# A change to a kernel

A Trainium2 kernel in raw Bass. Each change is traced through the code before it is run; then its result is given, and at the end why.

## The inputs

From the reference program:

~~~python
D_MODEL = 2048
BATCH = 1
SEQ = 256
DEPTH = 1
CONV_CH = 1024
CONV_K = 31
N_HEADS = 8
QK_NOPE = 128
QK_ROPE = 64
V_HEAD = 128
QK_HEAD = QK_NOPE + QK_ROPE
Q_LORA = 768
KV_LORA = 512
ATTN_CH = N_HEADS * V_HEAD
MIX_WIDTH = CONV_CH + ATTN_CH
IN_COLS = 2 * CONV_CH + Q_LORA + KV_LORA + QK_ROPE
ROPE_THETA = 10000.0
Q_BLOCK = 128
D_FF = ((8 * D_MODEL // 3 + 255) // 256) * 256
EPS = 1e-6
POOL_WIDTH = D_MODEL // 2
POOL_WINDOWS = (2, 4, 8, 16)
POOL_GROUP = POOL_WIDTH // len(POOL_WINDOWS)
LRU_WIDTH = D_MODEL // 2
LRU_HEADS = 8
LRU_HEAD_DIM = LRU_WIDTH // LRU_HEADS
CONV_WIDTH = 4
LRU_C = 8.0
MIX_WIDTH_2 = POOL_WIDTH + LRU_WIDTH
IN_PROJ_WIDTH = POOL_WIDTH + 2 * LRU_WIDTH
PEER_HEADS = 8
PEER_N_KEYS = 128
PEER_N_EXPERTS = PEER_N_KEYS * PEER_N_KEYS
PEER_D_KEY = 256
PEER_HALF = PEER_D_KEY // 2
PEER_TOPK = 16
PEER_CHUNK = 128
_drawn_inputs = setup_inputs
def setup_inputs(seed=0):
    out = dict(first_inputs(seed))
    for name, value in second_inputs(seed + 1).items():
        if name != "x":
            out[name + "_2"] = value
    return out
def setup_inputs(seed=0):
    import zlib
    import numpy as np
    out = dict(_drawn_inputs(seed))
    spreads = {}
    factors = {'conv_ln_b': 3.154,
     'norm1_g_2': 3.928,
     'pool_b_2': 7.617,
     'pool_scale_2': 18.987,
     'conv_b_2': 12.506,
     'gate_a_b_2': 64.0,
     'gate_x_b_2': 50.406,
     'norm2_g_2': 30.272,
     'norm_f_g_2': 7.851}
    for name, (base, spread) in spreads.items():
        noise = np.random.default_rng([zlib.crc32(name.encode()), seed]).standard_normal(out[name].shape)
        drawn = base * np.exp(spread * noise) if base else spread * noise
        out[name] = __import__('jax').numpy.asarray(drawn.astype(out[name].dtype))
    for name, factor in factors.items():
        out[name] = (out[name] * factor).astype(out[name].dtype)
    return out
~~~

## The kernel

This version passes the check below. Parts that the changes do not touch are left out, as marked.

~~~python
from contextlib import ExitStack
import numpy as np
import concourse.bass as bass
from concourse import mybir
ALU = mybir.AluOpType
ACT = mybir.ActivationFunctionType
AX = mybir.AxisListType
F32 = mybir.dt.float32
F32R = mybir.dt.float32r
I32 = mybir.dt.int32
U32 = mybir.dt.uint32
P = 128
S = 256
TT = S // P
D = 2048
DT = D // P
# ... lines 17 to 35 left out
NKEY = 128
TOPK = 16
HSLOTS = TT * TOPK
# ... lines 39 to 41 left out
DENSE = 1024
GATHERED = D - DENSE
EARLY = 87
ADDED_ROWS = 101
PRODUCTS = TT * HROWS
def row_order():
    products = [("u", t, n, k) for t in range(TT) for n in range(PH) for k in range(TOPK)]
    sums = [("v", t, n, k) for t in range(TT) for n in range(PH) for k in range(TOPK)]
    order, taken, first = [], 0, 2 * TOPK
    for j, what in enumerate(products):
# ... lines 52 to 56 left out
def row_user(table, t, n, k):
    if table == "u":
        return "dot"
    return "add" if t * HROWS + n * TOPK + k < ADDED_ROWS else "sum"
ROW_ORDER = row_order()
ROW_AT = {what: j for j, what in enumerate(ROW_ORDER)}
SCATTERED = ROW_AT["u", 1, 0, 8]
LATER = PRODUCTS + EARLY
ADDED_END = PRODUCTS + ADDED_ROWS
# ... lines 66 to 78 stand in the diff
            turn = (j - base) % len(ring) if ring else 0
            kept = [b for b in [*ring[turn:], *ring[:turn]] if b not in ROWS_LEFT.get(j, ())]
            ring, base = [*ROWS_AT[j], *kept], j
        b = ring[(j - base) % len(ring)]
        signal = ROWS_SIGNAL[b]
        uses[signal] = uses.get(signal, 0) + 1
        user = row_user(*what)
        count[user] = count.get(user, 0) + 1
        plan.append((b, uses[signal], count[user], before.get(b, before.get(ROWS_FROM.get(b)))))
        before[b] = (user, count[user])
    return plan
# ... lines 90 to 97 stand in the diff
def group_after(u, first):
    g, rest = divmod(u - first, 3)
    return g if rest == 0 and 0 <= g < GROUPS else None
RING = 4
TILE_HOMES = RING + 1
HIGHS = 3
UNIT = 2048
KU = 8
# ... lines 106 to 108 left out
def unit_plan():
    seq = [("in1", 26, True), ("kraw", 1, False), ("ukv", HEADS // 2, False), ("uq", HEADS, False), ("out1", 16, True)]
    for j, (_, n) in enumerate(CHUNKS):
# ... lines 112 to 131 left out
NI = {name: n for n, (name, _) in enumerate(NORMS)}
# ... lines 133 to 154 left out
def build(nc, A, out):
    PC, NPARAM = param_columns()
    with ExitStack() as ctx:
# ... lines 158 to 162 left out
        for name, words in (("raw", RING * UNIT), ("whi", 4 * 1024), ("wlo", 4 * 1024), ("xhi", DT * S), ("xlo", DT * S),
                            ("res", DT * S), ("tmp", DT * S), ("mix", DT * S), ("arena", 10240), ("rest", 4736), ("spare", 960)):
            place[name] = at
            at += words * 4
        def sb(name, region, start, shape, dt=F32):
            return nc.alloc_sbuf_tensor_at(name, shape, dt, offset=place[region] + 4 * start)
        raw = sb("raw", "raw", 0, [P, RING, UNIT])
# ... lines 170 to 172 left out
        xhi, xlo = x_split[:, :, 0, :], x_split[:, :, 1, :]
        res = sb("res", "res", 0, [P, DT, S])
# ... lines 175 to 207 left out
        conv_a = sb("conv_a", "arena", 0, [P, CT, S])
        conv_u = sb("conv_u", "arena", 2048, [P, CT, CPAD + S])
        q_lat = sb("q_lat", "arena", 4336, [P, QLT, S])
        kv_lat = sb("kv_lat", "arena", 5872, [P, KVT, S])
        k_raw = sb("k_raw", "arena", 6896, [P, S])
        sig = sb("sig", "arena", 7152, [P, 2, 2, S])
        sq_ln = sb("sq_ln", "arena", 2048, [P, CT, S])
        rot = sb("rot", "arena", 7152, [P, HEADS // 2, S])
        mean_b = sb("mean_b", "arena", 8176, [P, S])
        angle = sb("angle", "arena", 8432, [P, S])
        cosT = sb("cosT", "arena", 8688, [P, S])
        sinT = sb("sinT", "arena", 8944, [P, S])
        k_pe = sb("k_pe", "arena", 9200, [P, S])
        q_nope = sb("q_nope", "wlo", 2048, [P, HEADS, S])
        q_pe = sb("q_pe", "whi", 3072, [P, HEADS // 2, S])
        k_nope = sb("k_nope", "xlo", 0, [P, HEADS, S])
        v_tok = sb("v_tok", "xlo", 2048, [P, TT, HEADS * VH])
        h_split = sb("h_split", "arena", 0, [P, HCH, 2, S], F32R)
        hhi, hlo = h_split[:, :, 0, :], h_split[:, :, 1, :]
        silu = sb("silu", "arena", 2 * HCH * S, [P, 2, S])
        hid = sb("hid", "arena", 2 * HCH * S + 2 * S, [P, 2, S])
        LPAD = LCONV - 1
        p_u = sb("p_u", "arena", 0, [P, 8, WMAX + S])
        l_x = sb("l_x", "arena", 2176, [P, 8, LPAD + S])
        l_i = sb("l_i", "arena", 2176, [P, 8, S])
        l_gelu = sb("l_gelu", "arena", 4248, [P, 8, S])
        l_xc = sb("l_xc", "arena", 6296, [P, 8, S])
        win = sb("win", "arena", 8344, [P, WMAX + S])
        win2 = sb("win2", "arena", 8616, [P, WMAX + S])
        edge = sb("edge", "arena", 8888, [P, len(POOL_WINDOWS), WMAX])
# ... lines 238 to 240 left out
        acc = sb("acc", "arena", 0, [P, TT, D])
        keysT = sb("keysT", "tmp", 0, [P, 2 * PH, NKEY])
        gain_d = sb("gain_d", "arena", TT * D + 2 * PH * NKEY, [P, D])
        W0 = UNIT0["out2"] + 16
        ring = [("raw", (W0 + m) % RING * UNIT) for m in range(4)]
        homes = [("res", 0), ("res", D), ("tmp", D), ("arena", 2 * D), ("arena", 4 * D), ring[0]]
        homes += [("whi", 0), ("whi", D), ("wlo", 0), ("xlo", 0), ("xlo", D), ("wlo", D), ring[1]]
# ... lines 248 to 253 stand in the diff
        hot_homes = [("arena", 4 * D), ("arena", 4 * D + 2 * GROUP * NKEY), ("rest", sq_r_at)]
        hot_a = [sb(f"hot_a{m}", region, start, [P, GROUP, NKEY]) for m, (region, start) in enumerate(hot_homes)]
        hot_b = [sb(f"hot_b{m}", region, start + GROUP * NKEY, [P, GROUP, NKEY]) for m, (region, start) in enumerate(hot_homes)]
        HOTS = len(hot_homes)
        spread_all = sb("spread_all", "raw", 0, [P, TT, 5 * 16 * S])
# ... lines 259 to 264 stand in the diff
        v_hi = [sb(f"v_hi{m}", region, start, [P, DENSE], F32R) for m, (region, start) in enumerate(high_homes)]
# ... lines 266 to 273 stand in the diff
        wq = [sb(f"wq{m}", region, start, [P, KU, 2, P]) for m, (region, start) in enumerate(wq_homes)]
        qh = sq_r
        sc = [sb(f"sc{t}", "xhi", t * 2 * PH * NKEY, [P, PH, 2, NKEY]) for t in range(TT)]
        work = sb("work", "spare", 0, [P, 2, NKEY])
        cand = sb("cand", "spare", 256, [P, TOPK * TOPK])
        cand2 = sb("cand2", "spare", 512, [P, TOPK * TOPK])
        pick = sb("pick", "spare", 256, [P, 2, TOPK, TOPK])
        top_v = sb("top_v", "spare", 768, [P, 2, TOPK])
# ... lines 282 to 291 left out
        def parts(pair):
            v = pl_all[:, pair * 1024:(pair + 1) * 1024].rearrange("p (f h s) -> p f h s", f=2, h=2)
# ... lines 294 to 296 left out
        x_in = [sem(f"x_in{c}") for c in range(4)]
# ... lines 298 to 301 left out
        par_in = sem("par_in")
# ... lines 303 to 399 left out
        row_signal = [sem(f"row_full{n}") for n in range(18)]
        row_full = [row_signal[ROWS_SIGNAL[n]] for n in range(ROWS_ALL)]
        dot_done = sem("dot_done")
        row_added = sem("row_added")
        row_summed = sem("row_summed")
        turned_done = sem("turned_done")
        turned_ready = sem("turned_ready")
        hot_ready = sem("hot_ready")
# ... lines 408 to 413 stand in the diff
        dense_done = sem("dense_done")
# ... lines 415 to 421 stand in the diff
        fin_sq = sem("fin_sq")
        fin_inv = sem("fin_inv")
        fin_rstd = sem("fin_rstd")
        fin_out = sem("fin_out")
        gated, GATED = prob_ready, HEADS
        squared, SQUARED = s_ready, HEADS
        scan_in, SCAN_IN = s_max, HEADS
        stored = sem("stored")
# ... lines 430 to 435 left out
        def tile_landed(m):
            n = m % TILE_HOMES
            earlier = max(LOADS[u] for u in range(len(LOADS)) if u % RING == n) if n < RING else 1
            return 16 * (earlier + m // TILE_HOMES + 1)
        def sq_count(n, t4):
            return sum(8 if m in WIDE else -(-k // 4) for m, k in NORMS[:n]) + t4 + 1
        def tiles_before(n):
            return sum(k for m, k in NORMS[:n] if m not in LATE)
# ... lines 444 to 449 left out
        def plain(unit, *shape):
            n = int(np.prod(shape))
            v = raw[:, unit % RING, 0:n]
# ... lines 453 to 461 left out
        def _(sp):
            for c in range(4):
                if c == 2:
                    sp.dma_start(par[:], A["par"]).then_inc(par_in, 16)
                sp.dma_start(res[:, 4 * c:4 * c + 4, :], A["x"][:, 4 * c:4 * c + 4, :]).then_inc(x_in[c], 16)
            def slot_free(unit, i=None, step=0):
                if unit < RING:
                    return
                split, count = FREE[unit - RING]
                s = w_lo if split else plain_used
                if i is None:
                    sp.wait_ge(s, count)
                else:
                    sp.wait_ge(s, i * step + (count - step))
            def split_unit(unit, src, k=KU):
                dst = raw[:, unit % RING, 0:k * CG].rearrange("p (k c) -> p k c", k=k)
                sp.dma_start(dst, src).then_inc(slot_full[unit % RING], 16)
# ... lines 479 to 484 left out
            def groups(unit, n, parts, halves_first=False):
# ... lines 486 to 490 left out
                with sp.Fori(1, n) as i:
                    for j, (w, cols, step, k0, k) in enumerate(parts):
# ... lines 493 to 497 left out
            for u in range(UNIT0["kraw"] + 1):
                slot_free(u)
                sp.dma_start(raw[:, u % RING, :], A["w_in"][u]).then_inc(slot_full[u % RING], 16)
                if u == 3:
                    sp.dma_start(angle[:].bitcast(I32), A["positions"].broadcast_to([P, S])).then_inc(pos_in, 16)
            for n in range(HEADS // 2):
# ... lines 504 to 506 left out
                sp.dma_start(plain(u, KVT, c), block_of(A["w_ukv"], 0, KVT, n * c, c)).then_inc(slot_full[u % RING], 16)
            for m in range(HEADS):
# ... lines 509 to 511 left out
                for a in range(2):
                    for at, c, m in ((a * NOPE, 0, NOPE), (2 * NOPE + a * ROPE, NOPE, ROPE)):
                        src = block_of(A["w_uq"], half * QLT // 2, QLT // 2, (2 * n + a) * QK + c, m)
                        sp.dma_start(w[:, :, at:at + m], src).then_inc(slot_full[u % RING], 16)
            groups(UNIT0["out1"], 4, [(A["w_out"], j * CG, 2 * CG, 0, KU) for j in range(2)], True)
            for j, (t0, n) in enumerate(CHUNKS):
                groups(UNIT0[f"gu{j}"], n // 2, [(A[w], t0 * P, CG, 0, KU) for w in ("w_gate", "w_up")], j == 0)
                groups(UNIT0[f"down{j}"], 4, [(A["w_down"], a * CG, 2 * CG, t0, n // 2) for a in range(2)])
            for m in range(4):
                u = UNIT0["in2a"] + m
                slot_free(u)
                split_unit(u, block_of(A["w_in_2"], m // 2 * KU, KU, IN2_COLS[m % 2]))
            for n in range(2, 8):
                group(UNIT0["in2a"] + 2 * n, A["w_in_2"], IN2_COLS[n])
            for n, w in enumerate(("gate_a_w_2", "gate_x_w_2")):
                u = UNIT0["gates"] + n
                slot_free(u)
                sp.dma_start(plain(u, 8, P), A[w][0].rearrange("h p c -> p h c")).then_inc(slot_full[u % RING], 16)
            for n in range(8, 12):
                if n == 11:
                    u = UNIT0["pool"]
                    slot_free(u)
                    sp.dma_start(plain(u, 4, 2, 2 * P), A["pool_w_2"][0].rearrange("g (k p) c -> p g k c", p=P))\
                        .then_inc(slot_full[u % RING], 16)
                group(in2_unit(n), A["w_in_2"], IN2_COLS[n])
            groups(UNIT0["out2"], 4, [(A["w_out_2"], j * CG, 2 * CG, 0, KU) for j in range(2)])
            sp.wait_ge(lru_y, 8)
            sp.dma_start(gain_d[:], A["norm2_g_2"].broadcast_to([P, D])).then_inc(zgain_in, 16)
            sp.wait_ge(pool_done, 4)
            sp.dma_start(keysT[:], A["peer_keys_2"]).then_inc(keys_in, 16)
            for m in range(15):
                if 3 <= m < 7:
                    slot_free(W0 + m - 3)
                elif m == 7:
                    sp.wait_ge(piece_used, PIECE0["out2"] + 32)
                elif m >= 13:
                    sp.wait_ge(wq_used, 3)
                sp.dma_start(wq[m][:].rearrange("p k f c -> p (k f c)"), A["peer_wq_2"][m]).then_inc(wq_in[m], 16)
# ... lines 550 to 564 stand in the diff
                    sp.dma_start(out[0, t * P:(t + 1) * P, q * 512:(q + 1) * 512], acc[:, t, q * 512:(q + 1) * 512])\
                        .then_inc(stored, 16)
            sp.wait_ge(stored, 4 * 16 * TT)
        @block.gpsimd
        def _(pool):
            steps = [0]
            def link(ins):
                steps[0] += 1
# ... lines 573 to 597 left out
            pool.wait_ge(par_in, 16)
            pool.wait_ge(x_in[2], 16)
            nc.gpsimd.tensor_tensor(mix[:, 8:12, :], res[:, 8:12, :],
# ... lines 601 to 617 left out
            for m, name in enumerate(ADDED):
# ... lines 619 to 645 left out
            low = 0
            for j, (table, t, n, k) in enumerate(ROW_ORDER):
# ... lines 648 to 650 left out
                b, _, _, before = ROW_PLAN[j]
# ... lines 652 to 659 left out
                if before:
                    user, count = before
                    pool.wait_ge(used_by[user], count)
# ... lines 663 to 669 left out
        def _(pe):
# ... lines 671 to 868 left out
            def pair(n, between):
# ... lines 870 to 994 left out
            def token_rows(t):
                pe.wait_ge(norm_inv, NI["n2"] + 1)
                for m in range(4 * t, 4 * t + 4):
# ... lines 998 to 1005 left out
                    for f in range(4):
                        last = nc.tensor.transpose(bank[:, f * P:(f + 1) * P],
                                                   res[:, f4 * 4 + f, t * P:(t + 1) * P], ident[:])
# ... lines 1009 to 1014 left out
            for t in range(TT):
# ... lines 1016 to 1029 left out
            def add_row(t, n, k):
# ... lines 1031 to 1033 left out
                for c, width in ((1024, 512), (1536, 512)):
                    last = mm(pl_all[:, c:c + width], diag[:, (at - 1) % 4, :], row[b][:, c - DENSE:c - DENSE + width],
                              start=at == 1, stop=at == ADDED_ROWS, skip_group_check=True)
                last.then_inc(row_added, 1)
            def turn(t):
# ... lines 1039 to 1041 left out
                for m, src in enumerate((choice[:, t, 0, :], choice[:, t, 1, :], dots[:, t * HROWS:(t + 1) * HROWS])):
                    last = nc.tensor.transpose(pl[0][:, m * P:(m + 1) * P], src, ident[:])
                last.then_inc(turned_done, 1)
            def spread_group(t, g):
# ... lines 1046 to 1053 left out
                bank = banks[g % len(banks)]
                for c in range(GROUP):
                    last = mm(bank[:, c * NKEY:(c + 1) * NKEY], a[:, c, :], b[:, c, :], start=True, stop=True)
                last.then_inc(hot_used, 1)
            def dense(m):
                def part(weights, columns, first, final):
                    for t in range(TT):
                        for h in range(2):
# ... lines 1062 to 1068 stand in the diff
                pe.wait_ge(spread_high, INPUTS + m + 1)
                part(w_high, high, True, False)
                pe.wait_ge(tile_lo, PIECES + m + 1)
                part(w_high, low, False, False)
                pe.wait_ge(spread_low, INPUTS + m + 1)
                part(w_low, high, False, True).then_inc(tile_used, 1)
            pe.wait_ge(sc_ready, 2 * PH)
            u = 0
# ... lines 1077 to 1092 left out
            pe.wait_ge(spread_ready, TT * GROUPS)
            for m in range(NKEY):
                dense(m)
            pe.wait_ge(tile_used, NKEY)
            pe.sem_inc(dense_done, 1)
        @block.scalar
        def _(act):
            activation = nc.scalar.activation
            def copy(o, i):
                return nc.scalar.activation(o, i, ACT.Copy)
# ... lines 1103 to 1111 left out
            def norm_root(n, d=D):
# ... lines 1113 to 1122 left out
            def weights_hi(unit, piece, k=KU, i=None, step=0, halves=(0, 1), after=None, parts=(0, 1)):
                for half in halves:
                    u = unit + half
                    act.wait_ge(slot_full[u % RING], landed(u) if i is None else i * (2 * step) + landed(u))
                    w = raw[:, u % RING, 0:k * CG].rearrange("p (k f c) -> p k f c", k=k, f=2)
                    for f in parts:
# ... lines 1129 to 1133 left out
                        copy(whi[:, n % 4, 0:k, :], w[:, :, f, :]).then_inc(w_hi, 1)
            def input_hi(ready, gain, unit, piece, after):
                def square(t):
                    activation(tmp[:, t:t + 2, :], res[:, t:t + 2, :], ACT.Square).then_inc(norm_sq, 1)
                for t in range(0, DT, 2):
# ... lines 1139 to 1142 left out
                    activation(xhi[:, t + 1, :], res[:, t + 1, :], ACT.Copy, scale=col(gain, t + 1)).then_inc(x_hi, 1)
# ... lines 1144 to 1151 left out
            for c in range(4):
                act.wait_ge(x_in[c], 16)
                activation(tmp[:, 4 * c:4 * c + 4, :], res[:, 4 * c:4 * c + 4, :], ACT.Square).then_inc(norm_sq, 1)
            act.wait_ge(par_in, 16)
            for f in range(12, DT):
                activation(mix[:, f, :], res[:, f, :], ACT.Copy, scale=col("pre_mix_norm", f)).then_inc(x_gain, 1)
            norm_root(NI["x"])
            weights_hi(UNIT0["in1"], PIECE0["in1"], halves=(0,), parts=(0,))
            for t in range(0, DT, 2):
                act.wait_ge(norm_out, t + 2)
                copy(xhi[:, t:t + 2, :], mix[:, t:t + 2, :]).then_inc(x_hi, 1)
# ... lines 1163 to 1182 left out
            for g in range(1, len(IN1_COLS)):
                weights_hi(UNIT0["in1"] + 2 * g, PIECE0["in1"] + 4 * g)
                in1_out(g - 1)
                if g == 2:
                    act.wait_ge(freq_done, 1)
                    copy(small[:, 32:33], pg[0][:, 0:1]).then_inc(freq_read, 1)
# ... lines 1189 to 1201 left out
            copy(k_raw[:], pl[2][:, 0:S]).then_inc(in1_ready, 1)
            norm_root(NI["q"], QLT * P)
            for n in range(HEADS // 2):
                act.wait_ge(plain_used, PLAIN0["ukv"] + n + 1)
                copy(k_nope[:, 2 * n:2 * n + 2, :], two(pl[n])).then_inc(kv_ready, 1)
                if n % 2:
                    for a in range(2):
                        copy(v_tok[:, a, n // 2 * 512:(n // 2 + 1) * 512], pg[a][:]).then_inc(kv_ready, 1)
            def queries_out(n):
                act.wait_ge(qpe_done, n + 1)
                copy(q_pe[:, n, :], pg[0][:, 0:S]).then_inc(q_ready, 1)
                act.wait_ge(plain_used, PLAIN0["uq"] + 2 * n + 2)
                copy(q_nope[:, 2 * n:2 * n + 2, :], two(pl[n % 2])).then_inc(q_ready, 1)
# ... lines 1215 to 1231 left out
            def prob_out(hd):
# ... lines 1233 to 1235 left out
                copy(probT[:, hd % 2 * 512:hd % 2 * 512 + 3 * P], pg[1 + hd % 2][:, 0:3 * P]).then_inc(pT_ready, 1)
            def outputs(hd):
                act.wait_ge(o_done, hd + 1)
                copy(mix[:, 8 + hd, :], pg[1 + hd % 2][:, 0:S]).then_inc(o_ready, 1)
# ... lines 1240 to 1242 left out
            def out1_hi(t):
                copy(xhi[:, t:t + 2, :], mix[:, t:t + 2, :]).then_inc(x_hi, 1)
# ... lines 1245 to 1306 left out
            def layer(name, turns, copied, ready, src, sq, next_weights):
                u, n = UNIT0[name], PIECE0[name]
                def out(g, i=None):
                    done = n + 6 if g == 0 and i is None else n + 4 * (g + 1)
                    act.wait_ge(piece_used, done if i is None else i * 8 + done)
                    copy(two_tiles(src, g, i), parts(g % 2)[0]).then_inc(copied, 1)
# ... lines 1313 to 1328 left out
            for c, (t0, n) in enumerate(CHUNKS):
                u, pc = UNIT0[f"gu{c}"], PIECE0[f"gu{c}"]
                def gate_out(i=None):
# ... lines 1332 to 1334 left out
                    copy(silu[:], parts(0)[0]).then_inc(gate_copied, 1)
                    act.wait_ge(gate_scaled, pairs + 2 if i is None else i + (pairs + 2))
                    activation(silu[:], silu[:], ACT.Silu).then_inc(silu_ready, 1)
                def hidden_hi(at, i=None):
                    act.wait_ge(mul_ready, pairs + at + 2 if i is None else i + (pairs + at + 2))
                    d = hhi[:, 2 * at:2 * at + 2, :] if i is None else hhi[:, bass.ds(i * 2 + 2 * at, 2), :]
                    copy(d, hid[:]).then_inc(hid_hi, 1)
# ... lines 1342 to 1416 left out
            for t in range(0, DT, 4):
# ... lines 1418 to 1423 left out
                copy(xhi[:, t:t + 4, :], mix[:, t:t + 4, :]).then_inc(x_hi, 1)
            weights_hi(UNIT0["out2"], PIECE0["out2"], halves=(1,), parts=(1,))
            u, pc = UNIT0["out2"], PIECE0["out2"]
            def query_squares(g, i=None):
# ... lines 1428 to 1431 left out
                activation(sq_r[:, g % 2], two_tiles(res, g, i), ACT.Square).then_inc(norm_sq, 1)
# ... lines 1433 to 1445 left out
            def late_query_weights(m):
                nc.scalar.dma_start(wq[m][:].rearrange("p k f c -> p (k f c)"), A["peer_wq_2"][m]).then_inc(wq_in[m], 16)
            def query_copy(n, tokens=range(TT), done=wq_used, ready=wq_ready):
# ... lines 1449 to 1452 left out
                copy(qh[:, n % 2, :, c], pl[n % 2].rearrange("p (f s) -> p f s", f=2)[:, :, c]).then_inc(ready, 1)
            def score_copy(n, tokens=range(TT)):
                act.wait_ge(sc_done, 1 if n == 0 and tokens[0] == 0 else n + 2)
                bank = four(pl[2 + n % 2])
                for t in tokens:
                    copy(sc[t][:, n], bank[:, 2 * t:2 * t + 2]).then_inc(sc_ready, 1)
# ... lines 1459 to 1463 left out
            def gelu_dots(pair):
                act.wait_ge(dot_done, (pair + 1) * 2 * TOPK)
                d = dots[:, pair * 2 * TOPK:(pair + 1) * 2 * TOPK]
                activation(d, d, ACT.Gelu_apprx_tanh).then_inc(act_ready, 1)
            def weight_matrix(t, n, k):
# ... lines 1469 to 1471 left out
                if at > 4:
                    act.wait_ge(row_added, at - 4)
# ... lines 1474 to 1481 left out
            copy(small[:, 56:56 + TT], pl[3][:, 0:TT * P].rearrange("p (t c) -> p t c", t=TT)[:, :, 0]).then_inc(rstd_tok, 1)
            for m in range(8):
                act.wait_ge(tok_T, m + 1)
                t, f4 = m // 4, m % 4
                copy(acc[:, t, f4 * 512:(f4 + 1) * 512], pg[f4] if t == 0 else pl[3 - m % 2]).then_inc(tok_r, 1)
# ... lines 1487 to 1502 left out
            def turned_copy(t):
                act.wait_ge(turned_done, t + 1)
                copy(turned[:], pl[0][:, 0:3 * P].rearrange("p (m c) -> p m c", m=3)).then_inc(turned_ready, 1)
            def spread_copy(t, g):
                act.wait_ge(hot_used, t * GROUPS + g + 1)
                bank = pg[g % 3] if t else pl[g % 2]
                copy(spread[t][:, :, g * GROUP:(g + 1) * GROUP].rearrange("p i c -> p c i"),
# ... lines 1510 to 1526 left out
            for table, t, n, k in ROW_ORDER[:LATER]:
# ... lines 1528 to 1535 left out
                if u == TURNED:
                    turned_copy(0)
                    act.wait_ge(turned_ready, 1)
                    act.wait_ge(row_added, sum(ROW_ORDER[j][0] == "v" for j in range(SCATTERED)))
                    first_keys(0)
                g = group_after(u, TURNED + 8)
                if g is not None:
                    if g + 1 < GROUPS:
                        first_keys(g + 1)
                    spread_copy(0, g)
                u += 1
# ... lines 1547 to 1554 stand in the diff
                act.wait_ge(tile_hi, PIECES + m + 1)
                copy(pl_all[:, DENSE:], v_hi[m % HIGHS][:].bitcast(F32)).then_inc(high_copied, 1)
            def high_weights(m):
                copy(spread_hi[:, m % HIGHS], spread_all[:, :, m * P:(m + 1) * P]).then_inc(spread_high, 1)
            gelu_dots(PH - 1)
            for j in range(2):
                weight_matrix(*ROW_ORDER[LATER + j][1:])
            turned_copy(1)
# ... lines 1563 to 1570 left out
            act.wait_ge(spread_ready, TT * GROUPS)
            high_weights(0)
            def square(t, c, at):
                activation(scrap[:, t, c], acc[:, t, c], ACT.Square, accum_out=small[:, at:at + 1]).then_inc(fin_sq, 1)
            act.wait_ge(hot_used, TT * GROUPS)
            act.wait_ge(row_added, ADDED_ROWS)
            for m in range(1, NKEY):
# ... lines 1578 to 1583 left out
                if m == NKEY // 2:
                    act.wait_ge(sums_ready, 1)
                    square(0, slice(DENSE, D), 41)
            act.wait_ge(sums_ready, 2)
            square(1, slice(DENSE, D), 43)
            for t in range(TT):
                act.wait_ge(y_ready, t + 1)
                square(t, slice(0, DENSE), 40 + 2 * t)
            for t in range(TT):
                final_root(t)
        @block.vector
        def _(dve):
# ... lines 1596 to 1621 left out
            def weights_lo(unit, piece, k=KU, i=None, step=0, between=None, halves=(0, 1), early=False, parts=(0, 1)):
                for half in halves:
                    u = unit + half
                    w = raw[:, u % RING, 0:k * CG].rearrange("p (k f c) -> p k f c", k=k, f=2)
# ... lines 1626 to 1655 left out
            def x_gained(c):
                f = slice(4 * c, 4 * c + 4)
                dve.wait_ge(x_in[c], 16)
# ... lines 1659 to 1661 left out
            dve.wait_ge(par_in, 16)
# ... lines 1663 to 1668 left out
            for t in range(0, DT + 2, 2):
# ... lines 1670 to 1672 left out
                if t:
                    f = slice(t - 2, t)
                    dve.wait_ge(x_hi, SPLITS["in1"] + t // 2)
                    V.tensor_tensor(xlo[:, f, :], mix[:, f, :], xhi[:, f, :].bitcast(F32), ALU.subtract).then_inc(x_lo, 1)
# ... lines 1677 to 1735 left out
            for c in range(CT):
                V.tensor_tensor(conv_a[:, c, :], conv_a[:, c, :], mean_b[:], ALU.subtract).then_inc(centred, 1)
# ... lines 1738 to 1829 left out
            def residual(n, ready, next_gain, name, unit, piece, turn):
                dve.wait_ge(gained, 8 * turn)
                norm_scale(n, D)
                for k in range(9):
                    if k < 8:
# ... lines 1835 to 1838 left out
                        V.tensor_tensor(res[:, f, :], res[:, f, :], tmp[:, f, :], ALU.add).then_inc(ready, 1)
# ... lines 1840 to 1870 left out
            for c, (t0, n) in enumerate(CHUNKS):
# ... lines 1872 to 1878 left out
                def multiply(at, i=None):
# ... lines 1880 to 1885 left out
                    high, low = parts(1)
                    V.tensor_tensor(hid[:], silu[:], high, ALU.mult).then_inc(up_high, 1)
                    dve.wait_ge(up_high, k + 1 if i is None else i + (k + 1))
                    V.tensor_tensor(silu[:], silu[:], low, ALU.mult).then_inc(up_low, 1)
                    dve.wait_ge(up_low, k + 1 if i is None else i + (k + 1))
                    V.tensor_tensor(hid[:], hid[:], silu[:], ALU.add).then_inc(mul_ready, 1)
                def hidden_lo(at, i=None):
# ... lines 1893 to 1898 left out
                    V.tensor_tensor(d, hid[:], s.bitcast(F32), ALU.subtract).then_inc(hid_lo, 1)
# ... lines 1900 to 1916 left out
                def down_out(g, i=None):
                    dve.wait_ge(piece_used, pd + 4 * (g + 1) if i is None else i * 8 + (pd + 4 * (g + 1)))
                    d = two_tiles(tmp, g, i)
                    high, low = parts(g % 2)
# ... lines 1921 to 1924 left out
                    V.tensor_tensor(d, d, low, ALU.add).then_inc(down_ready, 1)
# ... lines 1926 to 2037 left out
            def out2_out(g, i=None):
                dve.wait_ge(piece_used, pc + 4 * (g + 1) if i is None else i * 8 + (pc + 4 * (g + 1)))
                r = two_tiles(res, g, i)
                high, low = parts(g % 2)
                V.tensor_tensor(r, r, high, ALU.add).then_inc(out2_added, 1)
                dve.wait_ge(out2_added, g + 1 if i is None else i * 2 + (g + 1))
                V.tensor_tensor(r, r, low, ALU.add).then_inc(out2_ready, 1)
# ... lines 2045 to 2081 left out
            def choose(t, n):
# ... lines 2083 to 2096 left out
                V.scalar_tensor_tensor(expert[:, at:at + TOPK], first, float(NKEY), second, ALU.mult, ALU.add).then_inc(sel_ready, 1)
                dve.wait_ge(sel_ready, t * PH + n + 1)
            def product(t, n, k):
# ... lines 2100 to 2102 left out
                V.tensor_tensor_reduce(row[b][:], row[b][:], z_tok[:], 1.0, 0.0, ALU.mult, ALU.add, dots[:, at:at + 1])\
                    .then_inc(dot_done, 1)
            def sum_row(t, n, k):
                b, use, count, _ = ROW_PLAN[ROW_AT["v", t, n, k]]
                at = t * HROWS + n * TOPK + k
                dve.wait_ge(row_full[b], 16 * use)
                if t == 0 and at == ADDED_ROWS:
                    dve.wait_ge(row_added, ADDED_ROWS)
                if count > 1:
                    dve.wait_ge(row_summed, count - 1)
                a = pl_all[:, 0:GATHERED] if t else pl_all[:, DENSE:]
                if (t, n, k) == (1, 0, 0):
                    V.tensor_scalar(a, row[b][:, 0:GATHERED], dots[:, at:at + 1], None, ALU.mult).then_inc(row_summed, 1)
                else:
                    V.scalar_tensor_tensor(a, row[b][:, 0:GATHERED], dots[:, at:at + 1], a, ALU.mult, ALU.add).then_inc(row_summed, 1)
            def add_sums(t):
                dve.wait_ge(row_summed, SUMMED_ROWS if t else HROWS - ADDED_ROWS)
                a = acc[:, t, DENSE:]
                V.tensor_tensor(a, a, pl_all[:, 0:GATHERED] if t else pl_all[:, DENSE:], ALU.add).then_inc(sums_ready, 1)
            def hot_group(t, g):
                n = t * GROUPS + g
                if n == 0:
                    dve.wait_ge(row_added, sum(ROW_ORDER[j][0] == "v" for j in range(SCATTERED)))
# ... lines 2126 to 2143 left out
            def add_dense(t):
                dve.wait_ge(dense_done, 1)
                a = acc[:, t, 0:DENSE]
                V.tensor_tensor(a, a, pg_all[:, t * 1024:t * 1024 + DENSE], ALU.add).then_inc(y_ready, 1)
            def row_weights(pair):
# ... lines 2149 to 2151 left out
                dve.wait_ge(sel_exp, 2 * pair + 2)
# ... lines 2153 to 2155 left out
                dve.wait_ge(act_ready, pair + 1)
                w = slice(first, first + 2 * TOPK)
                V.tensor_tensor(dots[:, w], gate[:, w], dots[:, w], ALU.mult).then_inc(weight_ready, 1)
            def final_scale(t):
                total = small[:, 34 + t:35 + t]
                link(V.tensor_tensor(total, small[:, 40 + 2 * t:41 + 2 * t], small[:, 41 + 2 * t:42 + 2 * t], ALU.add))
                link(V.tensor_scalar(total, total, 1.0 / D, EPS, ALU.mult, ALU.add))
                V.reciprocal(small[:, 34 + t:35 + t], small[:, 34 + t:35 + t]).then_inc(fin_inv, 1)
            def final_rows(t):
                dve.wait_ge(gain_in, 16)
                dve.wait_ge(fin_rstd, t + 1)
                for q in range(4):
                    c = slice(q * 512, (q + 1) * 512)
                    V.scalar_tensor_tensor(acc[:, t, c], acc[:, t, c], small[:, 36 + t:37 + t], gain_all[:, c], ALU.mult, ALU.mult)\
                        .then_inc(fin_out, 1)
            def experts(n_first, n_last, halves, done):
                m = slice(n_first, n_last)
# ... lines 2173 to 2187 left out
                V.scalar_tensor_tensor(expert[:, m], choice[:, 0, 0, m], float(NKEY), choice[:, 0, 1, m], ALU.mult, ALU.add)\
# ... lines 2189 to 2196 left out
            V.tensor_tensor(gate[:, 0:TOPK], ctop[:], ctop[:, 0:1].broadcast_to([P, TOPK]), ALU.subtract).then_inc(sel_max, 1)
# ... lines 2198 to 2204 left out
            for i in range(2 * PH):
                t, n = divmod(i, PH)
                if i == PH:
                    dve.wait_ge(tok_r, 8)
                    dve.wait_ge(dot_done, HROWS)
# ... lines 2210 to 2223 left out
            row_weights(PH - 1)
            dve.wait_ge(weight_ready, PH)
            for g in range(GROUPS):
                hot_group(1, g)
            def low_tile(m):
                if m < COPIED:
                    dve.wait_ge(tile_hi, PIECES + m + 1)
                    high = v_hi[m % HIGHS][:].bitcast(F32)
# ... lines 2232 to 2238 stand in the diff
                low_tile(m)
                for table, t, n, k in ROW_ORDER[ADDED_END + r:ADDED_END + rows_by(m)]:
                    sum_row(t, n, k)
                    if (t, n, k) == (1, 0, 7):
                        add_sums(0)
                r = rows_by(m)
            add_sums(1)
            for t in range(TT):
                add_dense(t)
            for t in range(TT):
# ... lines 2249 to 2252 left out
_INS = ['x', 'positions', 'par', 'w_in', 'w_uq', 'w_ukv', 'w_out', 'w_gate', 'w_up', 'w_down', 'w_in_2', 'pool_w_2',
        'gate_a_w_2', 'gate_x_w_2', 'w_out_2', 'norm2_g_2', 'peer_wq_2', 'peer_keys_2', 'peer_u_2', 'peer_v_dense',
        'peer_v_rows', 'norm_f_g_2']
def laid_out(inputs):
    a = {name: np.asarray(v) for name, v in inputs.items()}
    def block(w, k0, k, c, width):
        return w[k0 * P:(k0 + k) * P, c:c + width].reshape(k, P, width).transpose(1, 0, 2)
    a["x"] = a["x"][0].T.reshape(DT, P, S).transpose(1, 0, 2)
    a["conv_w_lo"], a["conv_w_hi"] = a["conv_w"][:, 0:16], a["conv_w"][:, 16:CONV_K]
    a["par"] = np.concatenate([a[name][0].reshape(rows, P).T for tile in PARAM_TILES for name, rows in tile], 1)
    w = a["w_in"][0]
    units = [block(w, half * KU, KU, c, CG).reshape(P, UNIT) for c in IN1_COLS for half in range(2)]
    k = block(w, 0, DT, 2 * CONV_CH + (QLT + KVT) * P, ROPE)
    units.append(np.concatenate([k, k], 2).reshape(P, UNIT))
    a["w_in"] = np.stack(units)
    w = a["peer_wq_2"][0]
# ... lines 2269 to 2275 stand in the diff
    import concourse.bacc as bacc
    from concourse.bass_utils import run_bass_kernel_spmd
    nc = bacc.Bacc("TRN2", target_bir_lowering=False, num_devices=1)
    arrays, args = {}, {}
    laid = laid_out(inputs)
    for name in _INS:
        a = np.ascontiguousarray(laid[name])
        arrays[f"in_{name}"] = a
        args[name] = nc.dram_tensor(f"in_{name}", a.shape, mybir.dt.from_np(a.dtype), kind="ExternalInput").ap()
    out = nc.dram_tensor("out", (1, S, D), F32, kind="ExternalOutput").ap()
# ... lines 2286 to 2288 left out
~~~

## The check

Each version is built for the chip and then run in the instruction-level simulator with its race detector on. The run must end, and the outputs must be finite and agree with the reference within bounds. A version can fail by a data race, a semaphore race, a deadlock, NaN or inf, wrong values, a read of memory that it has not written, or a refusal by the build. The simulator fills memory that was never written with NaN and refuses most reads of bytes that still belong to an earlier tile. The race detector takes semaphore waits and drains, with what follows from them, as order. Queue order serves between TensorE's matmuls and transposes, except in the row-tile case below; on another engine it does not order a compute instruction's write after an earlier compute instruction's read, whatever the distance. It also counts as data races, when nothing orders them, two engines on one PSUM bank and 32-partition quadrant, reads included; two matmuls from different row tiles of one tiling mode into one bank and quadrant; and two Pool instructions in which different Q7 cores both read or both write the same 16 partitions, the cores being counted from each operand's start partition. A wait on an engine's compute instruction covers its earlier compute instructions. Most reads of SBUF or PSUM bytes last written under another tensor's name are refused, padding included.

## Change 1, to the kernel above

~~~diff
--- before.py
+++ after.py
@@ -66,13 +66,17 @@
 SUMMED_ROWS = PRODUCTS - ADDED_ROWS
 ROWS_AT = {0: range(2), 2: range(2, 4), 8: range(4, 6), 20: range(6, 7), 24: range(7, 9), 31: range(9, 11), 37: range(11, 13),
            43: range(13, 17), SCATTERED: range(17, 18), LATER: range(18, 23)}
+SINGLE = 32
 ROWS_LEFT = {SCATTERED: (4, 5, 6, 7, 8, 11, 12, 13, 14), LATER: range(18)}
 ROWS_FREE = {2: 1, 8: 2, 20: 4, 24: 5, 31: 6, 37: 7, 43: PH}
-ROWS_ALL = 23
+ROWS_ALL = 27
 ROWS_FROM = {}
-ROWS_SIGNAL = [*range(18), *ROWS_LEFT[SCATTERED][0:5]]
+ROWS_SIGNAL = [*range(18), *ROWS_LEFT[SCATTERED]]
+def rows_by(m):
+    return min(SUMMED_ROWS, (m + 1) * SUMMED_ROWS // (NKEY - 6))
+ROWS_AT[ADDED_END + rows_by(SINGLE + 8)] = range(23, 27)
 def row_buffers():
-    before, uses, count, plan = {}, {}, {}, []
+    before, uses, count, plan = {b: ("tile", SINGLE) for b in range(23, 27)}, {}, {}, []
     ring, base = [], 0
     for j, what in enumerate(ROW_ORDER):
         if j in ROWS_AT:
@@ -90,8 +94,6 @@
 ROW_PLAN = row_buffers()
 GAIN_AT = 100
 COPIED = 40
-def rows_by(m):
-    return min(SUMMED_ROWS, (m + 1) * SUMMED_ROWS // (NKEY - 6))
 GROUP = 4
 GROUPS = P // GROUP
 TURNED = TOPK * (PH + 1)
@@ -248,6 +250,7 @@
         homes += [ring[2], ring[3], ("mix", 0), ("mix", D), ("tmp", 0)]
         row = [sb(f"row{n}", region, start, [P, D]) for n, (region, start) in enumerate(homes)]
         homes = [*(("xhi", m * GATHERED) for m in range(4)), ("arena", 3 * D)]
+        homes += [("arena", 2 * D), ("arena", 3 * D + DENSE), ("arena", 4 * D), ("arena", 4 * D + DENSE)]
         row += [sb(f"row{len(row) + n}", region, start, [P, GATHERED]) for n, (region, start) in enumerate(homes)]
         choice = sb("choice", "rest", choice_at, [P, TT, 2, HROWS])
         turned = sb("turned", "rest", turned_at, [P, 3, P])
@@ -259,6 +262,10 @@
         spread = [spread_all[:, t, 0:NKEY * P].rearrange("p (i c) -> p i c", i=NKEY) for t in range(TT)]
         tile_homes = [("arena", 2 * D), ("arena", 3 * D + DENSE), ("arena", 4 * D), ("arena", 4 * D + DENSE),
                       ("rest", choice_at)]
+        pair_homes = [("raw", 0), ("xlo", 0), ("raw", 2 * DENSE), ("xlo", 2 * DENSE)]
+        pair_from = [16, 16, 32, 32]
+        v_pair = [sb(f"v_pair{m}", region, start, [P, 2 * DENSE]) for m, (region, start) in enumerate(pair_homes)]
+        tile_homes += [(region, start + f * DENSE) for region, start in pair_homes for f in range(2)]
         high_homes = [("arena", 2 * D + DENSE), ("rest", choice_at + DENSE), ("rest", choice_at + 2 * DENSE)]
         v_tile = [sb(f"v_tile{m}", region, start, [P, DENSE]) for m, (region, start) in enumerate(tile_homes)]
         v_lo = [sb(f"v_lo{m}", region, start, [P, DENSE], F32R) for m, (region, start) in enumerate(tile_homes)]
@@ -266,8 +273,10 @@
         spread_hi = sb("spread_hi", "spare", 0, [P, HIGHS, TT, P], F32R)
         low_homes = [("rest", 0), ("rest", TT * P), ("rest", choice_at + 3 * DENSE)]
         spread_lo = [sb(f"spread_lo{m}", region, start, [P, TT, P], F32R) for m, (region, start) in enumerate(low_homes)]
-        gain_all = sb("gain_all", "raw", 3 * D, [P, D])
-        scrap = sb("scrap", "raw", 0, [P, TT, D])
+        gain_all = sb("gain_all", "res", 0, [P, D])
+        scrap = sb("scrap", "raw", 2 * D, [P, TT, D])
+        def tile_home(m):
+            return m % TILE_HOMES if m < SINGLE else TILE_HOMES + (m - SINGLE) % (2 * len(pair_homes))
         diag = sb("diag", "rest", sq_sum_at, [P, 4, P])
         wq_homes = [("tmp", D), ("arena", 2 * D), ("arena", 4 * D), *ring, ("whi", 0), ("whi", D), ("wlo", 0)]
         wq_homes += [("xlo", 0), ("xlo", D), ("wlo", D), *ring[1:]]
@@ -408,6 +417,7 @@
         hot_used = sem("hot_used")
         spread_ready = sem("spread_ready")
         tile_full = [*slot_full, x_in[0]]
+        pair_full = [*x_in[1:4], par_in]
         tile_hi, tile_lo = w_hi, w_lo
         spread_high, spread_low = x_hi, x_lo
         tile_used = sem("tile_used")
@@ -415,7 +425,7 @@
         sums_ready = sem("sums_ready")
         diag_ready = sem("diag_ready")
         y_ready = sem("y_ready")
-        used_by = {"dot": dot_done, "add": row_added, "sum": row_summed}
+        used_by = {"dot": dot_done, "add": row_added, "sum": row_summed, "tile": tile_used}
         act_ready = sem("act_ready")
         weight_ready = sem("weight_ready")
         z_ready = sem("z_ready")
@@ -550,15 +560,24 @@
             sp.wait_ge(sel_ready, TT * PH)
             sp.wait_ge(dot_done, PRODUCTS)
             sp.wait_ge(row_added, EARLY)
-            for m in range(NKEY):
+            for m in range(SINGLE):
                 if m == 2:
                     sp.wait_ge(hot_used, TT * GROUPS)
                     sp.wait_ge(row_added, ADDED_ROWS)
                 elif m >= TILE_HOMES:
                     sp.wait_ge(tile_used, m - TILE_HOMES + 1)
+                half = slice(m % 2 * DENSE, (m % 2 + 1) * DENSE)
+                sp.dma_start(v_tile[tile_home(m)][:], A["peer_v_dense"][m // 2][:, half]).then_inc(tile_full[m % TILE_HOMES], 16)
+            for m in range(SINGLE, NKEY, 2):
+                q = (m - SINGLE) // 2
+                if q < len(pair_homes):
+                    sp.wait_ge(tile_used, pair_from[q])
+                else:
+                    sp.wait_ge(tile_used, m - 2 * len(pair_homes) + 2)
                 if m == GAIN_AT:
                     sp.dma_start(gain_all[:], A["norm_f_g_2"].rearrange("(a n) -> a n", a=1).broadcast_to([P, D])).then_inc(gain_in, 16)
-                sp.dma_start(v_tile[m % TILE_HOMES][:], A["peer_v_dense"][m]).then_inc(tile_full[m % TILE_HOMES], 16)
+                q %= len(pair_homes)
+                sp.dma_start(v_pair[q][:], A["peer_v_dense"][m // 2]).then_inc(pair_full[q], 16)
             for t in range(TT):
                 for q in range(4):
                     sp.wait_ge(fin_out, 4 * t + q + 1)
@@ -1062,7 +1081,7 @@
                             last = mm(pg[2 * t + h], weights(t), columns[:, h * 512:(h + 1) * 512], start=(first and m == 0),
                                       stop=(final and m == NKEY - 1), skip_group_check=True)
                     return last
-                high, low = v_hi[m % HIGHS], v_lo[m % TILE_HOMES]
+                high, low = v_hi[m % HIGHS], v_lo[tile_home(m)]
                 w_high = lambda t: spread_hi[:, m % HIGHS, t, :]
                 w_low = lambda t: spread_lo[m % HIGHS][:, t, :]
                 pe.wait_ge(tile_hi, PIECES + m + 1)
@@ -1547,8 +1566,12 @@
             def high_tile(m):
                 if m >= HIGHS:
                     act.wait_ge(tile_used, m - HIGHS + 1)
-                act.wait_ge(tile_full[m % TILE_HOMES], tile_landed(m))
-                copy(v_hi[m % HIGHS][:], v_tile[m % TILE_HOMES][:]).then_inc(tile_hi, 1)
+                if m < SINGLE:
+                    act.wait_ge(tile_full[m % TILE_HOMES], tile_landed(m))
+                else:
+                    q = (m - SINGLE) // 2
+                    act.wait_ge(pair_full[q % len(pair_homes)], 16 * (q // len(pair_homes) + 2))
+                copy(v_hi[m % HIGHS][:], v_tile[tile_home(m)][:]).then_inc(tile_hi, 1)
             def high_copy(m):
                 act.wait_ge(sums_ready, 1)
                 act.wait_ge(tile_lo, PIECES + m)
@@ -2232,7 +2255,7 @@
                 else:
                     dve.wait_ge(high_copied, HIGH_COPIED + m - COPIED + 1)
                     high = pl_all[:, DENSE:]
-                V.tensor_tensor(v_lo[m % TILE_HOMES][:], v_tile[m % TILE_HOMES][:], high, ALU.subtract)\
+                V.tensor_tensor(v_lo[tile_home(m)][:], v_tile[tile_home(m)][:], high, ALU.subtract)\
                     .then_inc(tile_lo, 1)
             r = 0
             for m in range(NKEY):
@@ -2269,7 +2292,8 @@
     a["peer_wq_2"] = np.stack([block(w, m % 2 * KU, KU, m // 2 * CG, CG).reshape(P, UNIT) for m in range(2 * PH)])
     a["peer_keys_2"] = np.concatenate([a[name][0].transpose(2, 0, 1) for name in ("peer_keys1_2", "peer_keys2_2")], 1)
     v = a["peer_v_2"][0]
-    a["peer_v_dense"] = v[:, 0:DENSE].reshape(NKEY, NKEY, DENSE).transpose(1, 0, 2)
+    v_dense = v[:, 0:DENSE].reshape(NKEY, NKEY // 2, 2, DENSE)
+    a["peer_v_dense"] = v_dense.transpose(1, 0, 2, 3).reshape(NKEY // 2, NKEY, 2 * DENSE)
     a["peer_v_rows"] = v[:, DENSE:]
     return a
 def kernel(**inputs):
~~~

### Trace

1. The hunks in order.
- Constants: SINGLE = 32, ROWS_ALL 23 → 27, ROWS_SIGNAL extended, `rows_by` moved up, one new ROWS_AT key, `before` seeded with `("tile", 32)` for buffers 23..26.
- Row homes: four more [P, 1024] rows in arena at 2D, 3D+1024, 4D, 4D+1024.
- Tiles: new tensors `v_pair0..3` in raw and xlo; `tile_homes` grows from 5 to 13, so `v_tile5..12` and `v_lo5..12` lie over the pairs.
- `gain_all` moves to res 0, `scrap` to raw 2D; `tile_home(m)` is added.
- Semaphores: `pair_full` is x_in[1..3] and par_in; `used_by` gains "tile".
- SP: tiles 0..31 are loaded singly, 32..127 in pairs.
- PE, ACT, DVE: indices become `tile_home(m)`; ACT waits on `pair_full`.
- Host: `peer_v_dense` becomes [64, 128, 2048].

2. Row plan. PRODUCTS = 256, ADDED_END = 357, SUMMED_ROWS = 155. `rows_by(40)` = 41·155//122 = 52, so the new key is 409. The ring from LATER = 343 is 18..22; at 409, turn = 66 % 5 = 1, giving [23..26, 19, 20, 21, 22, 18]. `before.get(b, ...)` returns ("tile", 32) on first use, and afterwards ("sum", count). `rows_by` uses NKEY and SUMMED_ROWS, both defined above it. ROWS_SIGNAL has 18 + 9 = 27 entries, matching ROWS_ALL. Buffers 23..26 share the signals of 11..14, which left the ring at SCATTERED, and `uses[signal]` keeps counting. Consistent.

3. Can the wait on tile_used 32 for row 409 deadlock? DVE sums index 52 at the first m with `rows_by(m)` > 52, which is m = 41 (42·155//122 = 53). By then it has issued low_tile(0..41). Tile 31 needs only tiles and rows before that, and rows with index at most 51 do not wait for the tile count. No cycle appears in the printed lines.

4. Do rows 23..26 overwrite live bytes? They are exactly tile homes 0..3. After m = 31 `tile_home` returns 5 or more, so slots 0..3 are last used by tiles up to 31. PE's `tile_used` increment follows its waits on tile_hi, tile_lo and both spread semaphores, so count 32 covers the ACT and DVE reads as well. v_hi0 at 2D+1024 and row 22 at 3D are disjoint from them, and arena ends at 5D = 10240 words. Safe.

5. Pair homes against the spread. `spread_all` starts at raw 0 with 20480 words per t. xlo begins 8192 + 3·4096 = 20480 words after raw, so it is t = 1, word 0. Tile m's weights are words 128m to 128m+127 of each half. Pairs 0 and 1 take words 0..2047, weights of m = 0..15, and wait for tile_used 16. Pairs 2 and 3 take 2048..4095, m = 16..31, and wait for 32. For q = 4 (m = 40) the wait is 40 − 8 + 2 = 34, so tiles 32 and 33 are done. For m = 126 it is 120, so tiles 118 and 119 are done. The writes are ordered after the old readers.

6. gain_all and scrap. res is 4096 words past xlo, so gain_all takes the t = 1 weights of m = 32..47; at m = 100 SP has waited for tile_used 94. scrap takes words 4096..8191 of t = 0, weights of m = 32..63. At ACT's m = 64 the write is to scrap[0, 1024:2048], words 5120..6143, weights of m = 40..47. high_tile's wait `tile_used, m - HIGHS + 1` is near 62 there, though its call in lines 1578 to 1583 is left out. Either way the other square calls come later. scrap is disjoint from the pairs, which end at word 4096.

7. Semaphore counts. Each x_in[c] and par_in received 16 in the opening loads. Pair q is the (q//4 + 1)-th use, so the target is 16·(q//4 + 2): 32 for q = 0, and 13·16 = 208 for q = 47. Reuse of one semaphore waits for tile_used, which follows the previous landing, so no two loads in flight share one. The Trainium skill's DMA page says only the full 16 shows that the data landed; the targets respect that. The single loads keep 5 semaphores, and `tile_landed` still fits.

8. Layout. Row i·128 + 2p + f now sits at [p, i, f·1024:]. For m < 32 SP takes `[m // 2][:, half]` with f = m % 2. For pairs, tile 32 is home 5 = raw 0, and tile 33 is home 6 = raw 1024, matching f = 0 and 1 of pair 16. Tile 34 is home 7 = xlo 0. Tile 39 is home 12 = xlo 2·1024 + 1024. The values and addresses agree.

9. Under which name are those bytes written and read? SP writes `sp.dma_start(v_pair[q][:], A["peer_v_dense"][m // 2])`, and v_pair0 is its own tensor from `sb(f"v_pair{m}", region, start, [P, 2 * DENSE])`. ACT then runs `copy(v_hi[m % HIGHS][:], v_tile[tile_home(m)][:])`, with v_tile5 for m = 32, allocated separately by `sb(f"v_tile{m}", region, start, [P, DENSE])`. Nothing prints a write to v_tile5..12: the only v_tile write is the single loop, where `tile_home(m)` is at most 4. So v_tile5's bytes were last written as v_pair0. The check refuses most reads of bytes last written under another tensor's name.

10. Does some line make v_tile5 a view of v_pair0? Elsewhere views are slices: `spread` is cut from `spread_all`, and `hhi` from `h_split`. Here v_pair and v_tile are both results of `sb`, which calls `nc.alloc_sbuf_tensor_at` with distinct names. v_lo also aliases v_tile, but DVE writes v_lo under its own name before PE reads it, so that pattern stays within the rule. The pair tiles do not. DVE's low_tile has the same read, `v_tile[tile_home(m)][:]`, for m ≥ 32.

11. Weighing. Waits, counts, addresses and host layout hold together in the printed lines, and no race or deadlock was found. The one fault is certain on every schedule: at tile 32, after pair 0 lands, ACT reads v_tile5 while the bytes belong to v_pair0. The build allocates at explicit offsets and already accepts overlapping names, so a refusal there is less likely than one in the simulator. The forecast is a refused read of another tensor's bytes at the first paired tile.

Verdict before the run: it reads memory that it has not written, or goes out of bounds (chance of passing: 7 in 100).

### Result

The version read memory that it had not written, or went out of bounds.

~~~text
RuntimeError: Attempt to read data for sbuf tensor v_tile5_150 (id: 107) accessed memory that's potentially conflicting with
  - v_pair0_141 (line 170, 
~~~

## Trying a fix

Step 9 found this fault: the message's v_tile5 is tile home 5, the first half of v_pair0 at raw 0, read under its own name after the pair load. The message is cut after "(line 170, ". Homes 6 to 12 share the slip; all eight need to be slices of v_pair.

~~~diff
--- before.py
+++ after.py
@@ -268,5 +268,6 @@
         tile_homes += [(region, start + f * DENSE) for region, start in pair_homes for f in range(2)]
         high_homes = [("arena", 2 * D + DENSE), ("rest", choice_at + DENSE), ("rest", choice_at + 2 * DENSE)]
-        v_tile = [sb(f"v_tile{m}", region, start, [P, DENSE]) for m, (region, start) in enumerate(tile_homes)]
+        v_tile = [sb(f"v_tile{m}", region, start, [P, DENSE]) for m, (region, start) in enumerate(tile_homes[:TILE_HOMES])]
+        v_tile += [pair[:, f * DENSE:(f + 1) * DENSE] for pair in v_pair for f in range(2)]
         v_lo = [sb(f"v_lo{m}", region, start, [P, DENSE], F32R) for m, (region, start) in enumerate(tile_homes)]
         v_hi = [sb(f"v_hi{m}", region, start, [P, DENSE], F32R) for m, (region, start) in enumerate(high_homes)]
~~~

Homes 5 to 12 now name the tensor that SP's load writes, in pair_homes order, so ACT and DVE both read v_pair's bytes. DVE's v_lo write covers only the half already copied, and the other half keeps its owner. Addresses, waits and totals are unchanged. The remaining risk is a hidden fault in the later rows, scrap or gain_all, which the stopped run never reached, or in left-out lines. Chance of passing: 83 in 100.

The patched version passed the check.

The run confirms that the loads, counts, rows 23 to 26, `scrap` and `gain_all` pass together under the check; none was tested alone, and no chip run is shown. The patch only quiets the check: homes 5 to 12 keep their addresses, waits and data under the written tensor's name. It adds no order and gives up no part of the change. No other printed place needs the same mending.

## Why change 1 failed

The deciding rule is in the stated check: most reads of bytes last written under another tensor's name are refused. Before the change the single load and both reads used the same `v_tile[m % TILE_HOMES]`, so writer and readers shared a name.

By the code only the checker objects: ACT waits for the pair's full count, and the addressed bytes are the intended values. That makes it a naming fault.

The trace in hindsight. Steps 9 and 10 decided it: step 9 found the two names, and step 10 ruled out a view by the two separate `sb` calls.

Recounted: `rows_by(40)` = 52, key 409, turn 1, waits 34 and 120, targets 32 and 208, and xlo at word 20480 all hold.

Step 6 left the `high_tile` call to unprinted lines. The patched version's pass supports steps 3 to 8 on order, counts and layout, since the patch leaves those waits and addresses alone. No second fault showed.

To carry over. When a change merges several loads into one wider buffer, or otherwise changes the tensor that a write names, check that each later read goes through the tensor that last wrote the bytes or a slice of it; most reads through a separately allocated tensor at the same offset, not itself written since, are refused by this checker even when waits and bytes are right.
